# A change to a kernel

A Trainium2 kernel in Tile. Each change is traced through the code before it is run; then its result is given, and at the end why.

## The inputs

From the reference program:

~~~python
D_MODEL = 2048
BATCH = 1
SEQ = 256
DEPTH = 2
N_MIXERS = 2
N_RWKV = (DEPTH + 1) // 2
N_CONV = DEPTH // 2
HEAD_SIZE = 64
N_HEADS = D_MODEL // HEAD_SIZE
DECAY_LORA = 96
AAA_LORA = 96
VALUE_LORA = 64
GATE_LORA = 256
CONV_WIDTH = 31
FFN_CONV_WIDTH = 3
D_FF = ((8 * D_MODEL // 3 + 127) // 128) * 128
RMS_EPS = 1e-6
LN_EPS = 1e-5
GN_EPS = 64e-5
kernel_name = "rwkv7_conformer_conv_interleaved_adaln"
_first_inputs = setup_inputs
_narrow_inputs = setup_inputs
~~~

The reference program's inputs, by name, type and shape:

~~~text
x: float32 [1, 256, 2048]
c: float32 [1, 2048]
ada_w: float32 [2, 2048, 12288]
ada_b: float32 [2, 12288]
norm_mix_g: float32 [2, 2048]
norm_ffn_g: float32 [2, 2048]
rwkv_mu: float32 [1, 6, 2048]
rwkv_w_rkv: float32 [1, 3, 2048, 2048]
rwkv_w0: float32 [1, 2048]
rwkv_w1: float32 [1, 2048, 96]
rwkv_w2: float32 [1, 96, 2048]
rwkv_a0: float32 [1, 2048]
rwkv_a1: float32 [1, 2048, 96]
rwkv_a2: float32 [1, 96, 2048]
rwkv_v0: float32 [0, 2048]
rwkv_v1: float32 [0, 2048, 64]
rwkv_v2: float32 [0, 64, 2048]
rwkv_g1: float32 [1, 2048, 256]
rwkv_g2: float32 [1, 256, 2048]
rwkv_k_k: float32 [1, 2048]
rwkv_k_a: float32 [1, 2048]
rwkv_r_k: float32 [1, 32, 64]
rwkv_lnx_g: float32 [1, 2048]
rwkv_lnx_b: float32 [1, 2048]
rwkv_w_o: float32 [1, 2048, 2048]
conv_w_pw1: float32 [1, 2048, 4096]
conv_b_pw1: float32 [1, 4096]
conv_w_dw: float32 [1, 31, 2048]
conv_b_dw: float32 [1, 2048]
conv_ln_g: float32 [1, 2048]
conv_ln_b: float32 [1, 2048]
conv_w_pw2: float32 [1, 2048, 2048]
conv_b_pw2: float32 [1, 2048]
ffn_w_up: float32 [2, 2048, 11008]
ffn_w_dw: float32 [2, 3, 5504]
ffn_b_dw: float32 [2, 5504]
ffn_w_down: float32 [2, 5504, 2048]
final_norm_g: float32 [2048]
~~~

## The kernel

This version passes the check below. Parts that the changes do not touch are left out, as marked.

~~~python
# ... lines 1 to 3 stand in the diff
import concourse.bass as bass
import concourse.tile as tile
from concourse import mybir
from concourse._compat import with_exitstack
F32 = mybir.dt.float32
F32R = mybir.dt.float32r
AF = mybir.ActivationFunctionType
ALU = mybir.AluOpType
PSUM = bass.MemoryType.PSUM
DRAM = bass.MemoryType.DRAM
P = 128
T = 256
C = 2048
KT = C // P
F = 5504
FT = F // P
PARTS = ((0, 15), (15, 29), (29, FT))
SLOT = 260
L = 64
NC_ = T // L
DL = 96
# ... lines 25 to 33 stand in the diff
    ("gam_mix", 2 * KT), ("gam_ffn", 2 * KT), ("gam_fin", KT),
    ("ada_b", 2 * 6 * KT), ("c", KT), ("mu", 6 * KT),
    ("w0", KT), ("a0", KT), ("k_k", KT), ("k_a", KT), ("r_k", KT),
    ("lnx_g", KT), ("lnx_b", KT),
    ("b_pw1", 2 * KT), ("w_cdw", 31 * KT), ("b_cdw", KT), ("cln_g", KT), ("cln_b", KT), ("b_pw2", KT),
    ("w_fdw", 2 * 3 * FT), ("b_fdw", 2 * FT),
]
POFF = {}
_o = 0
# ... lines 43 to 46 left out
_CCOLS = [("ident", P), ("bones", P), ("cen", P), ("ones", P), ("bo32", 32), ("sel", P),
          ("strict", T), ("incl", 2 * L), ("smask", T), ("eps", 4), ("e4", 1)]
COFF = {}
_o = 0
for _n, _w in _CCOLS:
    COFF[_n] = (_o, _w)
    _o += _w
NCC = _o
@with_exitstack
def trunk_kernel(ctx: ExitStack, tc: tile.TileContext, a, out):
    nc = tc.nc
    cp = ctx.enter_context(tc.tile_pool(name="cp", bufs=1))
    pool = ctx.enter_context(tc.tile_pool(name="pool", bufs=1))
# ... lines 60 to 83 stand in the diff
        nc.vector.tensor_tensor(out=o, in0=x, in1=y, op=ALU.add)
    def vsub(o, x, y):
        nc.vector.tensor_tensor(out=o, in0=x, in1=y, op=ALU.subtract)
    def vmul(o, x, y):
        nc.vector.tensor_tensor(out=o, in0=x, in1=y, op=ALU.mult)
    def stt(o, x, s, y, op0=ALU.mult, op1=ALU.add):
        nc.vector.scalar_tensor_tensor(out=o, in0=x, scalar=s, in1=y, op0=op0, op1=op1)
    def act(o, i, func=AF.Identity, bias=0.0, scale=1.0):
        nc.scalar.activation(out=o, in_=i, func=func, bias=bias, scale=scale)
# ... lines 93 to 97 left out
    def K(n):
        o, w = COFF[n]
        return cst[:, o:o + w]
    def pc(n, i=0, w=1):
        return par[:, POFF[n] + i:POFF[n] + i + w]
    ident, bones, cen, ones, bo32, sel = (K(n) for n in ("ident", "bones", "cen", "ones", "bo32", "sel"))
    strict = K("strict").rearrange("p (c t) -> p c t", c=NC_)
    incl = K("incl").rearrange("p (c t) -> p c t", c=2)
    eps_rms, eps_ln, eps_gn = (K("eps")[:, i:i + 1] for i in range(3))
# ... lines 107 to 110 left out
    nkk_c = cp.tile([P, KT], F32, name="nkk_c")
    oka = cp.tile([P, KT], F32, name="oka")
    plc = cp.tile([P, KT, NC_], F32, name="plc")
    def mod(l, piece, f):
        return md[l][:, piece * KT + f:piece * KT + f + 1]
    def ada(l, piece, f):
        r = raw_tile()
        nc.sync.dma_start(out=r, in_=a["ada"][l, piece, f])
        for q in range(2):
            s = slice(q * C // 2, (q + 1) * C // 2)
            nc.vector.tensor_tensor_reduce(
                out=r[:, s], in0=r[:, s], in1=cb[:, s], scale=1.0,
                scalar=mod(l, piece, f) if q else pc("ada_b", (l * 6 + piece) * KT + f),
                op0=ALU.mult, op1=ALU.add, accum_out=mod(l, piece, f))
        if piece in (1, 4):
            g = "gam_mix" if piece == 1 else "gam_ffn"
            j = 0 if piece == 1 else KT
            stt(geff[l][:, j + f:j + f + 1], mod(l, piece, f), 1.0, pc(g, l * KT + f), ALU.add, ALU.mult)
    jobs = []
    def bg(n):
        for _ in range(min(n, len(jobs))):
            ada(*jobs.pop(0))
    def split_w(r, k0, k1, step=1024, eng=None):
        w = (k1 - k0) * P
        hi = pool.tile([P, 1024], F32R, tag="hi", bufs=3, name=nm("hi"))
        v = r[:, k0 * P:k1 * P]
        lo = pool.tile([P, 1024], F32R, tag="lo", bufs=3, name=nm("lo"))
        for o in range(0, w, step):
            s = slice(o, min(w, o + step))
            nc.scalar.copy(hi[:, s], v[:, s])
            (eng or nc.vector).tensor_tensor(out=lo[:, s], in0=v[:, s], in1=hi[:, s], op=ALU.subtract)
        return hi, lo
    def mm_pair(acc, hi, lo, j, x, first, last, wide):
        c = slice(j * P, (j + 1) * P)
        if wide:
            nc.tensor.matmul(acc, lhsT=hi[:, c], rhs=x.rearrange("p a t -> p (a t)"), start=first, stop=False)
        else:
            nc.tensor.matmul(acc[:, :T], lhsT=hi[:, c], rhs=x[:, 0, :], start=first, stop=False)
            nc.tensor.matmul(acc[:, :T], lhsT=hi[:, c], rhs=x[:, 1, :], start=False, stop=False)
        nc.tensor.matmul(acc[:, :T], lhsT=lo[:, c], rhs=x[:, 0, :], start=False, stop=last)
    def load_w(src):
        w = src.shape[-1]
# ... lines 153 to 162 stand in the diff
            for k in range(k0, k1):
                for acc, (hi, lo) in zip(accs, sp):
                    mm_pair(acc, hi, lo, k - k0, ops[k], k == 0, k == n - 1, wide)
# ... lines 166 to 174 stand in the diff
        return acc
    def split_x(src, o):
        nc.scalar.copy(o[:, 0, :], src)
        vsub(o[:, 1, :], src, o[:, 0, :])
    def evac(acc, o):
        t = t1()
        nc.scalar.copy(t, acc[:, T:])
        vadd(o, acc[:, :T], t)
    def sq_acc(st, x):
        s = t1()
        act(s, x, AF.Square)
        if st[0] is None:
            st[0] = s
# ... lines 188 to 194 stand in the diff
        r = t1()
        nc.vector.reciprocal(r, s)
        return r
    hs = [slot() for _ in range(KT // 2)]
    def hv(f):
        return hs[f // 2][:, f % 2, :T]
    for i in range(KT // 2):
        nc.sync.dma_start(out=hs[i][:, :, :T], in_=a["xT"][:, 2 * i:2 * i + 2, :])
# ... lines 203 to 207 left out
    nc.vector.tensor_scalar(out=omu, in0=pc("mu", 0, 6 * KT), scalar1=-1.0, scalar2=1.0, op0=ALU.mult, op1=ALU.add)
    nc.vector.tensor_scalar(out=nkk_c, in0=pc("k_k", 0, KT), scalar1=-1.0, scalar2=None, op0=ALU.mult)
    nc.vector.tensor_scalar(out=oka, in0=pc("k_a", 0, KT), scalar1=-1.0, scalar2=1.0, op0=ALU.mult, op1=ALU.add)
    def xmix(n, f, t):
        act(t, hv(f), scale=omu[:, n * KT + f:n * KT + f + 1])
        stt(t[:, 1:T], hv(f)[:, 0:T - 1], pc("mu", n * KT + f), t[:, 1:T])
    tw = cp.tile([P, T], F32, name="tw")
    ta = cp.tile([P, T], F32, name="ta")
    tg = cp.tile([P, 2, T], F32, name="tg")
# ... lines 217 to 225 stand in the diff
        nc.sync.dma_start(out=lw, in_=a["lw1"][f])
        pa = ps("y")
        for q in range(2):
            r = raw_tile()
            nc.sync.dma_start(out=r, in_=a["ada_s"][f, q])
            for k in range(8):
                g, kk = k % 4, 8 * q + k
                nc.tensor.matmul(pa[32 * g:32 * g + 32, :T], lhsT=cc[:, kk, :], rhs=r[:, k * T:(k + 1) * T],
                                 start=kk < 4, stop=kk >= 12, skip_group_check=True)
        rk = load_w(a["w_k"][f])
        sb = t1()
        nc.scalar.copy(sb, pa[:, :T])
        for j in range(2):
            nc.tensor.matmul(pa[:, 256 + j:257 + j], lhsT=sb[:, j * P:(j + 1) * P], rhs=K("e4"), start=True, stop=True, skip_group_check=True)
        for j in range(2):
            piece = 1 - j
            vadd(mod(0, piece, f), pa[:, 256 + j:257 + j], pc("ada_b", piece * KT + f))
        stt(geff[0][:, f:f + 1], mod(0, 1, f), 1.0, pc("gam_mix", f), ALU.add, ALU.mult)
        ahead[f] = (lw, rk)
    ada_s(0)
    for f in range(KT):
        lwv, rk = ahead.pop(f)
        vmul(hv(f), hv(f), rstd)
        act(hv(f), hv(f), bias=mod(0, 0, f), scale=geff[0][:, f:f + 1])
# ... lines 250 to 252 left out
        x1 = t1()
        xmix(1, f, x1)
        o = slot(F32R)
        split_x(x1, o)
        xk.append(o)
        for k0 in range(0, KM, KM // 2):
            hi, lo = split_w(rk, k0, k0 + KM // 2)
            for m in range(k0, k0 + KM // 2):
                c = slice((m - k0) * P, (m - k0 + 1) * P)
                d = kps[m // 2][:, (m % 2) * T:(m % 2) * T + T]
                nc.tensor.matmul(d, lhsT=hi[:, c], rhs=o[:, 0, :], start=s and m % 2 == 0, stop=False, skip_group_check=True)
                nc.tensor.matmul(d, lhsT=hi[:, c], rhs=o[:, 1, :], start=False, stop=False, skip_group_check=True)
                nc.tensor.matmul(d, lhsT=lo[:, c], rhs=o[:, 0, :], start=False, stop=e, skip_group_check=True)
        xm = [t1() for _ in range(3)]
        for j, n in enumerate((3, 4, 5)):
            xmix(n, f, xm[j])
        nc.tensor.matmul(lwa[:DL, :T], lhsT=lwv[:, 0:DL], rhs=xm[0], start=s, stop=e, skip_group_check=True)
# ... lines 270 to 296 stand in the diff
    dT = dp.tile([P, 2, 32, 32], F32, name="dT")
    dTn = dp.tile([P, 32, 32], F32, name="dTn")
    hrs = [slice(h * L, h * L + L) for h in range(2)]
# ... lines 300 to 389 stand in the diff
        for b in range(2):
            m = Xm[b][:, :s * n].rearrange("p (j t) -> p j t", j=s)
            vmul(m, X[b][:, :s, s:s + 1].to_broadcast(sh), X[b][:, s:s + 1, s + 1:].to_broadcast(sh))
# ... lines 393 to 436 stand in the diff
            for b in range(2):
# ... lines 438 to 474 stand in the diff
            for h in range(2):
                r0, r1 = slice(h * L, h * L + 32), slice(h * L + 32, h * L + 64)
                nc.tensor.matmul(py[r1, c * 32:c * 32 + 32], lhsT=n21[r0, c, h, :], rhs=tn[r0, c, :], start=True, stop=True, skip_group_check=True)
# ... lines 478 to 550 stand in the diff
            for j in range(2):
# ... lines 552 to 558 stand in the diff
            act(yc, yc, bias=pc("lnx_b", f), scale=pc("lnx_g", f))
            vadd(yc, yc, bv)
# ... lines 561 to 605 stand in the diff
    xs = [None] * (KT // 2)
    def xview(f):
        return xs[f // 2][:, f % 2, :T]
    bg(99)
    st = [None]
    waccs = linears([a["w_o"][f] for f in range(3)], yo)
    for f in range(KT):
        if f % 2 == 0:
            xs[f // 2] = slot()
            nc.sync.dma_start(out=xs[f // 2][:, :, :T], in_=a["xT"][:, f:f + 2, :])
        ada(0, 2, f)
        acc = waccs[f] if f < 3 else linear(a["w_o"][f], yo)
        t = t1()
        act(t, acc[:, T:], scale=mod(0, 2, f))
        stt(t, acc[:, :T], mod(0, 2, f), t)
        vadd(xview(f), xview(f), t)
        sq_acc(st, xview(f))
    def norm_operand(l, which, st, keep=None):
        rstd = rstd_of(st)
        res = []
        for f in range(KT):
            if keep is None:
                t = t1()
            else:
                if f % 2 == 0:
                    kp = slot()
                t = kp[:, f % 2, :T]
                keep.append(t)
            vmul(t, xview(f), rstd)
            act(t, t, bias=mod(l, 3 * which, f), scale=geff[l][:, which * KT + f:which * KT + f + 1])
            o = slot(F32R)
            split_x(t, o)
            res.append(o)
        return res
    def ffn(l, st):
        ops = norm_operand(l, 1, st)
        nst = [None]
        up = lambda f: a["w_up"][l, f]
        first = linears([up(0), up(FT), up(1)], ops)
        owed = [0.0]
        def pace(x):
            owed[0] += x
            bg(int(owed[0]))
            owed[0] -= int(owed[0])
        for f0, f1 in PARTS:
            hid = []
            for f in range(f0, f1):
                pgt = first[2 * f] if f < 2 else linear(up(f), ops)
                g = t1()
                evac(pgt, g)
                cacc = t1()
                wc = POFF["w_fdw"] + (l * FT + f) * 3
                act(cacc, g, bias=pc("b_fdw", l * FT + f), scale=par[:, wc + 2:wc + 3])
                for d in (1, 2):
                    stt(cacc[:, d:], g[:, :T - d], par[:, wc + 2 - d:wc + 3 - d], cacc[:, d:])
                act(cacc, cacc, AF.Silu)
                pvl = first[1] if f == 0 else linear(up(FT + f), ops)
                v = t1()
                evac(pvl, v)
                vmul(cacc, cacc, v)
                o = slot(F32R)
                split_x(cacc, o)
                hid.append(o)
                pace(1.25)
            for f in range(KT):
                acc = linear(a["w_dn"][l, f][:, f0 * P:f1 * P], hid)
                t = t1()
                act(t, acc[:, T:], scale=mod(l, 5, f))
                stt(t, acc[:, :T], mod(l, 5, f), t)
                vadd(xview(f), xview(f), t)
                if f1 == FT:
                    sq_acc(nst, xview(f))
                pace(0.58)
        bg(99)
        return nst
    jobs += [(0, 5, f) for f in range(KT)]
    for p0 in (0, 3):
        for f in range(KT):
            jobs += [(1, p0 + 1, f), (1, p0, f)]
# ... lines 685 to 698 stand in the diff
        o = ds[f][:, 0, :]
        act(o, u, bias=pc("b_cdw", f), scale=par[:, wc + 30:wc + 31])
# ... lines 701 to 709 stand in the diff
        nc.tensor.matmul(psum, lhsT=ones, rhs=ds[f], start=f == 0, stop=f == KT - 1)
    mean, var, r = t1(), t1(), t1()
    act(mean, psum[:, :T], scale=1.0 / C)
    vmul(var, mean, mean)
    stt(var, psum[:, T:], 1.0 / C, var, ALU.mult, ALU.subtract)
    nc.vector.tensor_scalar(out=var, in0=var, scalar1=0.0, scalar2=None, op0=ALU.max)
    act(var, var, AF.Sqrt, bias=eps_ln)
    nc.vector.reciprocal(r, var)
    vmul(mean, mean, r)
    cops = []
    for f in range(KT):
        t = ds[f][:, 0, :]
        vmul(t, t, r)
        vsub(t, t, mean)
        act(t, t, AF.Silu, bias=pc("cln_b", f), scale=pc("cln_g", f))
        o = slot(F32R)
        split_x(t, o)
        cops.append(o)
    st = [None]
    first = linears([a["w_pw2"][f] for f in range(3)], cops, wide=False)
    for f in range(KT):
        ada(1, 2, f)
        acc = first[f] if f < 3 else linear(a["w_pw2"][f], cops, wide=False)
        t = t1()
        act(t, acc[:, :T], bias=pc("b_pw2", f))
        stt(xview(f), t, mod(1, 2, f), xview(f))
# ... lines 736 to 739 left out
    for f in range(KT):
        stt(xview(f), xview(f), pc("gam_fin", f), rstd, ALU.mult, ALU.mult)
        if f % 2:
            nc.sync.dma_start(out=out[:, f - 1:f + 1, :], in_=xs[f // 2][:, :, :T])
def _consts():
# ... lines 745 to 749 left out
    blk = (i[:, None] // L == i[None, :] // L).astype(np.float32)
    put("ident", np.eye(P))
    put("bones", blk)
    put("cen", np.eye(P) - blk / L)
    put("ones", np.ones((P, P)))
    b32 = np.zeros((P, 32))
    b32[:L, 0] = 1
    b32[L:, 1] = 1
    put("bo32", b32)
    sel = np.zeros((P, P))
    for g in range(4):
        sel[32 * g, :L] = 1
        sel[32 * g + 1, L:] = 1
    put("sel", sel)
    s, t = (i % L)[:, None], np.arange(L)[None, :]
    strict, incl = (t > s), (t >= s)
    put("strict", np.tile(strict[:, None], (1, NC_, 1)))
    put("incl", np.tile(incl[:, None], (1, 2, 1)))
    put("smask", np.tile((np.arange(T) % L != 0)[None], (P, 1)))
# ... lines 769 to 777 left out
def _layout(i):
# ... lines 779 to 784 left out
    parts = {
        "gam_mix": _cols(i["norm_mix_g"]), "gam_ffn": _cols(i["norm_ffn_g"]), "gam_fin": _cols(i["final_norm_g"]),
        "ada_b": _cols(i["ada_b"]), "c": _cols(i["c"]), "mu": _cols(i["rwkv_mu"][0]),
        "w0": _cols(i["rwkv_w0"]), "a0": _cols(i["rwkv_a0"]), "k_k": _cols(i["rwkv_k_k"]), "k_a": _cols(i["rwkv_k_a"]),
        "r_k": _cols(i["rwkv_r_k"].reshape(1, C)), "lnx_g": _cols(i["rwkv_lnx_g"]), "lnx_b": _cols(i["rwkv_lnx_b"]),
# ... lines 790 to 803 left out
    d["w_k"] = c(i["rwkv_w_rkv"][0, 1][:, :KM * P]).reshape(KT, P, KM * P)
# ... lines 805 to 807 left out
    d["w_rkv"] = np.stack([_pack(w) for w in i["rwkv_w_rkv"][0]])
# ... lines 809 to 814 left out
def kernel(**inputs):
    import concourse.bacc as _bacc
    from concourse.bass_utils import run_bass_kernel_spmd as _run
# ... lines 818 to 826 left out
~~~

## The check

Each version is built for the chip and then run in the instruction-level simulator with its race detector on. The run must end, and the outputs must be finite and agree with the reference within bounds. A version can fail by a data race, a semaphore race, a deadlock, NaN or inf, wrong values, a read of memory that it has not written, or a refusal by the build. The simulator fills memory that was never written with NaN and refuses most reads of bytes that still belong to an earlier tile. Tile gives a tile its slot at its first write; tiles of one tag take their slots in the order in which the code first writes them, while other ready work may be reordered; a deadlock over slots is found when the kernel is built.

## Change 1, to the kernel above

~~~diff
--- before.py
+++ after.py
@@ -1,3 +1,4 @@
+import heapq
 import math
 from contextlib import ExitStack
 import numpy as np
@@ -25,9 +26,25 @@
 RMS_EPS = 1e-6
 LN_EPS = 1e-5
 GN_EPS = 64e-5
-PREP_AT = 1
-V_TO = 8
-GN_AT = 4
+NS = 44
+NT = 26
+V0 = 8
+RP = 1
+PL = 10
+VL = 3
+RS = (1, 1)
+RG1 = 0
+VPOOL = 1
+SQI = 1
+NF = 4
+PD = 14.6
+PU = 1.4
+BG_K = 1
+BG_G = 2
+BGT = 8.0
+VS = 0.42
+V1 = 0.0
+VP = 1.0
 KM = 10
 KAPPA = math.exp(-0.5)
 _PCOLS = [
@@ -60,24 +77,25 @@
     pp = ctx.enter_context(tc.tile_pool(name="pp", bufs=1, space=PSUM))
     dp = ctx.enter_context(tc.tile_pool(name="dp", bufs=1, space=DRAM))
     cnt = [0]
+    SQ = (nc.sync, nc.gpsimd, nc.scalar)[SQI]
     def nm(s):
         cnt[0] += 1
         return f"{s}_{cnt[0]}"
     def slot(dt=F32):
         if dt == F32R:
-            return pool.tile([P, 2, T], F32R, tag="s2", bufs=40, name=nm("s"))
-        return pool.tile([P, 2, SLOT], F32, tag="s2", bufs=40, name=nm("s"))
+            return pool.tile([P, 2, T], F32R, tag="s2", bufs=NS, name=nm("s"))
+        return pool.tile([P, 2, SLOT], F32, tag="s2", bufs=NS, name=nm("s"))
     def slot512():
         return slot().rearrange("p a t -> p (a t)")[:, :2 * T]
     def t1():
-        return pool.tile([P, T], F32, tag="t1", bufs=12, name=nm("t"))
+        return pool.tile([P, T], F32, tag="t1", bufs=NT, name=nm("t"))
     def raw_tile():
         return pool.tile([P, 2048], F32, tag="raw", bufs=4, name=nm("raw"))
-    PB = {"mm": 2, "g": 2, "c": 2, "y": 2}
+    PB = {"mm": 1, "g": 3, "c": 2, "y": 2}
     cyc = [0]
     def ps(tag=None):
         if tag is None:
-            tag = ("mm", "g", "c", "y")[cyc[0] % 4]
+            tag = ("mm", "g", "c", "g", "y", "g", "c", "y")[cyc[0] % 8]
             cyc[0] += 1
         return pp.tile([P, 512], F32, tag=tag, bufs=PB[tag], name=nm("ps"))
     def vadd(o, x, y):
@@ -153,10 +171,11 @@
         r = raw_tile()
         nc.sync.dma_start(out=r[:, :w], in_=src)
         return r
-    def linears(srcs, ops, tag=None, wide=True, eng=None):
+    def linears(srcs, ops, tag=None, wide=True, eng=None, raws=None):
         n = len(ops)
-        accs = [ps(tag) for _ in srcs]
-        raws = [load_w(s) for s in srcs]
+        if raws is None:
+            raws = [load_w(s) for s in srcs]
+        accs = [ps(tag) for _ in raws]
         for k0 in range(0, n, 8):
             k1 = min(n, k0 + 8)
             sp = [split_w(r, k0, k1, eng=eng) for r in raws]
@@ -166,9 +185,8 @@
         return accs
     def linear(src, ops, tag=None, wide=True, eng=None):
         return linears([src], ops, tag, wide, eng)[0]
-    def linear_native(src, hs32, tag=None):
+    def linear_native(r, hs32, tag=None):
         acc = ps(tag)
-        r = load_w(src)
         n = len(hs32)
         for k in range(n):
             nc.tensor.matmul(acc[:, :T], lhsT=r[:, k * P:(k + 1) * P], rhs=hs32[k], start=k == 0, stop=k == n - 1)
@@ -188,7 +206,7 @@
         else:
             vadd(st[0], st[0], s)
     def rstd_of(st):
-        p = ps("c")
+        p = ps("g")
         nc.tensor.matmul(p[:, :T], lhsT=ones, rhs=st[0], start=True, stop=True)
         s = t1()
         act(s, p[:, :T], AF.Sqrt, bias=eps_rms, scale=1.0 / C)
@@ -217,9 +235,9 @@
     cc = slot512().rearrange("p (k m) -> p k m", k=KT)
     nc.gpsimd.memset(cc, 0.0)
     act(cc[:, :, 0:1], pc("c", 0, KT).unsqueeze(2), AF.Silu)
-    kps = [ps(t) for t in ("mm", "mm", "g", "g", "c")]
+    kps = [ps(t) for t in ("mm", "g", "g", "g", "c")]
     lwa, lg = ps("c"), ps("y")
-    xk, kt = [], []
+    xk, xr, xv32, xvp, kt = [], [], [], [], []
     ahead = {}
     def ada_s(f):
         lw = slot().rearrange("p a t -> p (a t)")[:, :448]
@@ -270,27 +288,23 @@
         nc.tensor.matmul(lwa[:DL, T:], lhsT=lwv[:, DL:2 * DL], rhs=xm[1], start=False, stop=e, skip_group_check=True)
         nc.tensor.matmul(lg[:, :T], lhsT=lwv[:, 2 * DL:2 * DL + P], rhs=xm[2], start=s, stop=e, skip_group_check=True)
         nc.tensor.matmul(lg[:, T:], lhsT=lwv[:, 2 * DL + P:2 * DL + 2 * P], rhs=xm[2], start=False, stop=e, skip_group_check=True)
+        x0 = t1()
+        xmix(0, f, x0)
+        o = slot(F32R)
+        split_x(x0, o)
+        xr.append(o)
+        if f % 2 == 0:
+            xvp.append(slot())
+        xv32.append(xvp[-1][:, f % 2, :T])
+        xmix(2, f, xv32[f])
     act(tw[:DL], lwa[:DL, :T], AF.Tanh)
     nc.scalar.copy(ta[:DL], lwa[:DL, T:])
     act(tg.rearrange("p a t -> p (a t)"), lg, AF.Sigmoid)
-    ktp = [slot() for _ in range(KM // 2)]
-    for j in range(KM // 2):
-        nc.scalar.copy(ktp[j][:, :, :T], kps[j].rearrange("p (a t) -> p a t", a=2))
-        kt += [ktp[j][:, 0, :T], ktp[j][:, 1, :T]]
+    for m in range(KM):
+        kt.append(t1())
+        nc.scalar.copy(kt[m], kps[m // 2][:, (m % 2) * T:(m % 2) * T + T])
     for f in range(KT):
         jobs += [(0, 4, f), (0, 3, f)]
-    def mix_operand(n):
-        res = []
-        for f in range(KT):
-            t = t1()
-            xmix(n, f, t)
-            o = slot(F32R)
-            split_x(t, o)
-            res.append(o)
-        return res
-    pslots = [slot() for _ in range(KT // 2)]
-    def pv(f):
-        return pslots[f // 2][:, f % 2, :].rearrange("p (c t) -> p c t", c=NC_)
     dAR = dp.tile([KT, P, NC_, 2, L], F32, name="dAR")
     dBK = dp.tile([KT, P, NC_, 2, L], F32, name="dBK")
     dN = dp.tile([P, 2, 32, 32], F32, name="dN")
@@ -300,90 +314,132 @@
     def ch(v):
         return v.rearrange("p (c t) -> p c t", c=NC_)
     for f in range(KM, KT):
-        acc = linear(a["w_rkv"][1, f], xk, "mm", wide=False)
-        if f % 2 == 0:
-            ktp.append(slot())
-        kt.append(ktp[-1][:, f % 2, :T])
+        acc = linear(a["w_rkv"][1, f], xk, ("mm", "y")[f % 2], wide=False)
+        kt.append(t1())
         nc.scalar.copy(kt[f], acc[:, :T])
-    xr, xrp = [], []
-    for f in range(KT):
-        if f % 2 == 0:
-            xrp.append(slot())
-        xr.append(xrp[-1][:, f % 2, :T])
-        xmix(0, f, xr[f])
+        bg(BG_K)
+    pslots = []
+    def pv(f):
+        return pslots[f // 2][:, f % 2, :].rearrange("p (c t) -> p c t", c=NC_)
+    rw, rdone = {}, set()
+    def r_load(f):
+        if f in rdone or f >= KT:
+            return
+        rdone.add(f)
+        rw[f] = load_w(a["w_rkv"][0, f])
     def r_tile(f):
-        acc = linear_native(a["w_rkv"][0, f], xr, "mm")
+        r_load(f)
+        acc = linears(None, xr, ("c", "y")[f % 2], False, None, [rw.pop(f)])[0]
         vmul(pv(f)[:, :, 1:L + 1], ch(acc[:, :T]), pv(f)[:, :, 1:L + 1])
         nc.sync.dma_start(out=dAR[f, :, :, 1, :], in_=pv(f)[:, :, 1:L + 1])
-    for gq in range(4):
-        fs = range(4 * gq, 4 * gq + 4)
-        sg, av, sqs = {}, {}, {}
+    def step_a(f, rn2, sg):
+        g = f % 4
+        pb = ps("g")
+        nc.tensor.matmul(pb[:, :T], lhsT=sel[32 * g:32 * g + 32], rhs=rn2[32 * g:32 * g + 32], start=True, stop=True)
+        cum = t1()
+        nc.vector.tensor_tensor_scan(out=cum, data0=K("smask"), data1=sg, initial=0.0, op0=ALU.mult, op1=ALU.add)
+        if f % 2 == 0:
+            pslots.append(slot())
+        pf = pv(f)
+        nc.gpsimd.memset(pf[:, :, 0:1], 1.0)
+        act(pf[:, :, 1:L + 1], ch(cum), AF.Exp, scale=-KAPPA)
+        act(cum, cum, AF.Exp, scale=KAPPA)
+        nc.gpsimd.tensor_copy(plc[:, f, :], pf[:, :, L:L + 1].rearrange("p c o -> p (c o)"))
+        nk = t1()
+        stt(nk, kt[f], nkk_c[:, f:f + 1], pb[:, :T], ALU.mult, ALU.mult)
+        return cum, nk
+    def step_b(f, pi, nk, av):
+        pf = pv(f)
+        an, bk = slot(), slot512()
+        bk = bk.rearrange("p (c j t) -> p c j t", c=NC_, j=2)
+        At, Nt = an[:, 0, :T], an[:, 1, :T]
+        Bt, Kt = bk[:, :, 0, :], bk[:, :, 1, :]
+        ap = t1()
+        vmul(ap, av, pi)
+        act(av, av, bias=oka[:, f:f + 1], scale=pc("k_a", f))
+        vmul(ch(At), ch(nk), pf[:, :, 0:L])
+        stt(Bt, ch(nk), -1.0, ch(ap), ALU.mult, ALU.mult)
+        pg = ps("g")
+        for c in range(NC_):
+            for hr in hrs:
+                cs = slice(c * L, c * L + L)
+                nc.tensor.matmul(pg[hr, cs], lhsT=Bt[hr, c], rhs=At[hr, cs], start=True, stop=True, skip_group_check=True)
+        kp = t1()
+        vmul(kp, kt[f], av)
+        vmul(Kt, ch(kp), ch(pi))
+        nc.sync.dma_start(out=dAR[f, :, :, 0, :], in_=ch(At))
+        nc.sync.dma_start(out=dBK[f], in_=bk)
+        return Nt, pg
+    def step_c(f, Nt, pg):
+        vmul(Nt, pg[:, :T], K("strict"))
+        for h in range(2):
+            for b in range(2):
+                r0 = h * L + b * 32
+                nc.sync.dma_start(
+                    out=dN[f * 8 + h * 4:f * 8 + h * 4 + 4, b].rearrange("c s t -> s c t"),
+                    in_=ch(Nt)[r0:r0 + 32, :, b * 32:b * 32 + 32])
+    rnext, vraw = [0], {}
+    def r_more(n):
+        for _ in range(n):
+            if rnext[0] < KT:
+                for q in range(RP):
+                    r_load(rnext[0] + q)
+                r_tile(rnext[0])
+                rnext[0] += 1
+    for gh in range(2):
+        fs = range(8 * gh, 8 * gh + 8)
+        sg, av, sqs, rn2 = {}, {}, {}, {}
         for f in fs:
             sqs[f] = t1()
             act(sqs[f], kt[f], AF.Square, scale=pc("k_k", f))
+            if f % 4 == 3:
+                psn = ps("y")
+                for i in range(4):
+                    nc.tensor.matmul(psn[32 * i:32 * i + 32, :T], lhsT=bo32, rhs=sqs[f - 3 + i], start=True, stop=True, skip_group_check=True)
+                rn = t1()
+                act(rn, psn[:, :T], AF.Sqrt)
+                nc.vector.tensor_scalar(out=rn, in0=rn, scalar1=1e-12, scalar2=None, op0=ALU.max)
+                rn2[f // 4] = t1()
+                nc.vector.reciprocal(rn2[f // 4], rn)
+        for f in fs:
             l2 = pool.tile([P, T], F32, tag="l2", bufs=2, name=nm("l2"))
             nc.sync.dma_start(out=l2[:DL], in_=a["lw2"][f])
-            pw = ps("c")
+            pw = ps("g")
             nc.tensor.matmul(pw[:, :T], lhsT=l2[:DL, 0:P], rhs=tw[:DL], start=True, stop=True, skip_group_check=True)
             nc.tensor.matmul(pw[:, T:], lhsT=l2[:DL, P:2 * P], rhs=ta[:DL], start=True, stop=True, skip_group_check=True)
             sa = slot()
             sg[f], av[f] = sa[:, 0, :T], sa[:, 1, :T]
             act(sg[f], pw[:, :T], AF.Sigmoid, bias=pc("w0", f))
             act(av[f], pw[:, T:], AF.Sigmoid, bias=pc("a0", f))
-        psn = ps("y")
-        for f in fs:
-            g = f % 4
-            nc.tensor.matmul(psn[32 * g:32 * g + 32, :T], lhsT=bo32, rhs=sqs[f], start=True, stop=True, skip_group_check=True)
-        rn = t1()
-        act(rn, psn[:, :T], AF.Sqrt)
-        nc.vector.tensor_scalar(out=rn, in0=rn, scalar1=1e-12, scalar2=None, op0=ALU.max)
-        rn2 = t1()
-        nc.vector.reciprocal(rn2, rn)
-        for f in fs:
-            g = f % 4
-            pb = ps("y")
-            nc.tensor.matmul(pb[:, :T], lhsT=sel[32 * g:32 * g + 32], rhs=rn2[32 * g:32 * g + 32], start=True, stop=True)
-            cum = t1()
-            nc.vector.tensor_tensor_scan(out=cum, data0=K("smask"), data1=sg[f], initial=0.0, op0=ALU.mult, op1=ALU.add)
-            pf = pv(f)
-            nc.gpsimd.memset(pf[:, :, 0:1], 1.0)
-            act(pf[:, :, 1:L + 1], ch(cum), AF.Exp, scale=-KAPPA)
-            pi = t1()
-            act(pi, cum, AF.Exp, scale=KAPPA)
-            nc.gpsimd.tensor_copy(plc[:, f, :], pf[:, :, L:L + 1].rearrange("p c o -> p (c o)"))
-            nk = t1()
-            stt(nk, kt[f], nkk_c[:, f:f + 1], pb[:, :T], ALU.mult, ALU.mult)
-            an, bk = slot(), slot512()
-            bk = bk.rearrange("p (c j t) -> p c j t", c=NC_, j=2)
-            At, Nt = an[:, 0, :T], an[:, 1, :T]
-            Bt, Kt = bk[:, :, 0, :], bk[:, :, 1, :]
-            vmul(ch(At), ch(nk), pf[:, :, 0:L])
-            ap = t1()
-            vmul(ap, av[f], pi)
-            stt(Bt, ch(nk), -1.0, ch(ap), ALU.mult, ALU.mult)
-            act(av[f], av[f], bias=oka[:, f:f + 1], scale=pc("k_a", f))
-            vmul(ap, kt[f], av[f])
-            vmul(Kt, ch(ap), ch(pi))
-            pg = ps("g")
-            for c in range(NC_):
-                for hr in hrs:
-                    cs = slice(c * L, c * L + L)
-                    nc.tensor.matmul(pg[hr, cs], lhsT=Bt[hr, c], rhs=At[hr, cs], start=True, stop=True, skip_group_check=True)
-            vmul(Nt, pg[:, :T], K("strict"))
-            nc.sync.dma_start(out=dAR[f, :, :, 0, :], in_=ch(At))
-            nc.sync.dma_start(out=dBK[f], in_=bk)
-            for h in range(2):
-                for b in range(2):
-                    r0 = h * L + b * 32
-                    nc.sync.dma_start(
-                        out=dN[f * 8 + h * 4:f * 8 + h * 4 + 4, b].rearrange("c s t -> s c t"),
-                        in_=ch(Nt)[r0:r0 + 32, :, b * 32:b * 32 + 32])
-    for f in range(3):
-        r_tile(f)
-    X = [pool.tile([P, 32, 32], F32, tag="big", bufs=4, name=nm("X")) for _ in range(2)]
+        if gh:
+            r_more(RG1)
+        sa_, sb_ = {}, {}
+        for i, f in enumerate(fs):
+            if i == 0:
+                sa_[f] = step_a(f, rn2[f // 4], sg[f])
+            if i < 7:
+                sa_[f + 1] = step_a(f + 1, rn2[(f + 1) // 4], sg[f + 1])
+            sb_[f] = step_b(f, *sa_.pop(f), av[f])
+            if i:
+                step_c(f - 1, *sb_.pop(f - 1))
+            if i % RS[gh] == RS[gh] - 1:
+                r_more(1)
+            if gh == 0 and i % 3 == 2:
+                bg(BG_G)
+        if gh:
+            for f in range(VL):
+                vraw[f] = load_w(a["w_rkv"][2, f])
+        step_c(fs[-1], *sb_.pop(fs[-1]))
+    X = raw_tile()
+    X = [X[:, b * 1024:(b + 1) * 1024].rearrange("p (s t) -> p s t", s=32) for b in range(2)]
     for b in range(2):
-        nc.sync.dma_start(out=X[b], in_=dN[:, b])
+        SQ.dma_start(out=X[b], in_=dN[:, b])
     Xm = [slot512(), slot512()]
+    vt = {}
+    def v_tile(f):
+        acc = linear_native(vraw.pop(f) if f in vraw else load_w(a["w_rkv"][2, f]), xv32, ("c", "y")[f % 2])
+        vt[f] = t1()
+        nc.scalar.copy(vt[f], acc[:, :T])
     def inv_step(s):
         n = 31 - s
         sh = [P, s, n]
@@ -393,44 +449,64 @@
         for b in range(2):
             m = Xm[b][:, :s * n].rearrange("p (j t) -> p j t", j=s)
             vadd(X[b][:, :s, s + 1:], X[b][:, :s, s + 1:], m)
+    ld = {}
+    tts = [slot512().rearrange("p (c t) -> p c t", c=NC_) for _ in range(4)]
+    aris = [[slot512().rearrange("p (c j t) -> p c j t", c=NC_, j=2) for _ in range(2)] for _ in range(4)]
+    for t in tts:
+        nc.gpsimd.memset(t, 0.0)
+    for p in aris:
+        for h in range(2):
+            nc.gpsimd.memset(p[h][hrs[1 - h]], 0.0)
+    def prep_load(f):
+        ari = aris[f % 4]
+        bk = slot512().rearrange("p (c j t) -> p c j t", c=NC_, j=2)
+        for h, hr in enumerate(hrs):
+            nc.sync.dma_start(out=ari[h][hr], in_=dAR[f, hr])
+        nc.sync.dma_start(out=bk[hrs[0]], in_=dBK[f, hrs[0]])
+        nc.sync.dma_start(out=bk[hrs[1], :, 1, :], in_=dBK[f, hrs[1], :, 0, :])
+        nc.sync.dma_start(out=bk[hrs[1], :, 0, :], in_=dBK[f, hrs[1], :, 1, :])
+        ld[f] = (ari, bk)
     for s in range(1, 31):
         inv_step(s)
-        if s % 2 == 0 and s < 28:
-            r_tile(2 + s // 2)
+        if s in (PL, PL + 4):
+            prep_load((s - PL) // 4)
+        if s % NF == 1:
+            if rnext[0] < KT:
+                r_more(1)
+            elif len(vt) < V0:
+                v_tile(len(vt))
+    r_more(KT)
+    xv = []
+    for f in range(KT):
+        xv.append(slot(F32R))
+        split_x(xv32[f], xv[f])
+    while len(vt) < V0:
+        v_tile(len(vt))
     for b in range(2):
-        nc.gpsimd.memset(X[b].rearrange("p s t -> p (s t)")[:, ::33], 1.0)
-        nc.sync.dma_start(out=dT[:, b], in_=X[b])
+        nc.vector.memset(X[b].rearrange("p s t -> p (s t)")[:, ::33], 1.0)
+        SQ.dma_start(out=dT[:, b], in_=X[b])
     for q in range(2):
         xt = slot512().rearrange("p (a b) -> p a b", a=16)
         nc.vector.tensor_copy(xt, X[0][:, :, 16 * q:16 * q + 16].rearrange("p s t -> p t s"))
-        nc.sync.dma_start(out=dTn[:, 16 * q:16 * q + 16], in_=xt)
-    xv = mix_operand(2)
-    yo = [None] * KT
+        SQ.dma_start(out=dTn[:, 16 * q:16 * q + 16], in_=xt)
     def small(tag, w, bufs):
         return pool.tile([P, w], F32, tag=tag, bufs=bufs, name=nm(tag))
+    st_, bvs, ycs, sqs, yop = {}, {}, {}, {}, []
+    yo = [None] * KT
+    VE = [nc.gpsimd if VPOOL else nc.vector]
     def v_gen(f):
         acc = ps("mm")
         r = load_w(a["w_rkv"][2, f])
+        yield 0
         for k0 in range(0, KT, 8):
-            hi, lo = split_w(r, k0, k0 + 8, 512)
+            hi, lo = split_w(r, k0, k0 + 8, 512, VE[0])
             for k in range(k0, k0 + 8):
-                mm_pair(acc, hi, lo, k - k0, xv[k], k == 0, k == KT - 1, True)
-                yield 0.337
-        vt[f] = small("vt", T, 3)
-        evac(acc, vt[f])
-    def prep_gen(f):
-        by = bys[f] = slot()
-        v = vt[f]
-        ari = pool.tile([P, 2, NC_, 2, L], F32, tag="big", bufs=4, name=nm("ari"))
-        bk = slot512().rearrange("p (c j t) -> p c j t", c=NC_, j=2)
-        for h, hr in enumerate(hrs):
-            nc.gpsimd.memset(ari[hrs[1 - h], h], 0.0)
-            nc.sync.dma_start(out=ari[hr, h], in_=dAR[f, hr])
-        nc.sync.dma_start(out=bk[hrs[0]], in_=dBK[f, hrs[0]])
-        nc.sync.dma_start(out=bk[hrs[1], :, 1, :], in_=dBK[f, hrs[1], :, 0, :])
-        nc.sync.dma_start(out=bk[hrs[1], :, 0, :], in_=dBK[f, hrs[1], :, 1, :])
-        tt = slot512().rearrange("p (c t) -> p c t", c=NC_)
-        nc.gpsimd.memset(tt, 0.0)
+                mm_pair(acc, hi, lo, k - k0, xv[k], k == 0, k == KT - 1, False)
+                yield VS
+        vt[f] = t1()
+        nc.scalar.copy(vt[f], acc[:, :T])
+    def prep_load2(f):
+        tt = tts[f % 4]
         tn = pool.tile([P, NC_, 32], F32, tag="tn", bufs=3, name=nm("tn"))
         for h in range(2):
             rows = slice(f * 8 + h * 4, f * 8 + h * 4 + 4)
@@ -438,37 +514,35 @@
                 r0 = h * L + b * 32
                 nc.sync.dma_start(out=tt[r0:r0 + 32, :, r0:r0 + 32], in_=dT[rows, b].rearrange("c s t -> s c t"))
             nc.sync.dma_start(out=tn[h * L:h * L + 32], in_=dTn[rows].rearrange("c s t -> s c t"))
+        ld[f] += (tt, tn)
+    def load_gen(f):
+        if f not in ld:
+            prep_load(f)
+        prep_load2(f)
+        yield 0
+    def prep_gen(f):
+        ari, bk, tt, tn = ld.pop(f)
+        v = vt.pop(f)
         gr = slot512().rearrange("p (h c t) -> p h c t", h=2, c=NC_)
         tk = slot512().rearrange("p (h c t) -> p h c t", h=2, c=NC_)
         uv = slot512().rearrange("p (c h t) -> p c h t", c=NC_, h=2)
-        sv = slot512().rearrange("p (c h t) -> p c h t", c=NC_, h=2)
         n21 = pool.tile([P, NC_, 2, 32], F32, tag="n21", bufs=2, name=nm("n21"))
-        for h, hr in enumerate(hrs):
-            nc.gpsimd.memset(sv[hr, 0, h, :], 0.0)
-        st_[f] = (by, ari, tt, gr, tk, uv, sv)
-        pvt = ps("g")
-        for h, hr in enumerate(hrs):
-            orow = hrs[1 - h]
-            for c in range(NC_):
-                cs = slice(c * L, c * L + L)
-                nc.tensor.matmul(pvt[orow, cs], lhsT=v[:, cs], rhs=cen[:, hr], start=True, stop=True, skip_group_check=True)
-                if c % 2:
-                    yield 0.25
-            nc.scalar.copy(uv[orow, :, h, :], ch(pvt[orow, :T]))
-            nc.gpsimd.tensor_copy(sv[orow, :, h, :], uv[orow, :, h, :])
+        st_[f] = (ari, tt, gr, tk, uv)
+        yield 0
         for c in range(NC_):
             pg = ps("g")
             pgv = pg[:, :T].rearrange("p (h j t) -> p h j t", h=2, j=2)
             bkc = bk[:, c].rearrange("p j t -> p (j t)")
-            nc.tensor.matmul(pg[:, :T], lhsT=bkc, rhs=ari[:, :, c].rearrange("p h j t -> p h (j t)"), start=True, stop=True, skip_group_check=True)
+            for h in range(2):
+                nc.tensor.matmul(pg[:, h * P:(h + 1) * P], lhsT=bkc, rhs=ari[h][:, c].rearrange("p j t -> p (j t)"), start=True, stop=True, skip_group_check=True)
             nc.tensor.matmul(pg[:, T:T + P], lhsT=bkc, rhs=ident, start=True, stop=True, skip_group_check=True)
             nc.scalar.copy(n21[:, c], pgv[:, :, 0, 32:64])
             for h in range(2):
                 orow = hrs[1 - h]
-                vmul(ari[orow, h, c, 0, :], pgv[orow, h, 0, :], strict[orow, 0, :])
+                vmul(ari[h][orow, c, 0, :], pgv[orow, h, 0, :], strict[orow, 0, :])
             vmul(gr[:, :, c, :], pgv[:, :, 1, :], incl)
             nc.scalar.copy(tk[:, :, c, :], pg[:, T:T + P].rearrange("p (h t) -> p h t", h=2))
-            yield 0.65
+            yield PU
         py = ps("g")
         ysb = pool.tile([P, NC_, 32], F32, tag="ysb", bufs=3, name=nm("ys"))
         for c in range(NC_):
@@ -478,73 +552,87 @@
         for h in range(2):
             r1 = slice(h * L + 32, h * L + 64)
             nc.scalar.copy(ysb[r1].rearrange("p c t -> p (c t)"), py[r1, :P])
-        yield 0.5
         rk = t1()
         for h, hr in enumerate(hrs):
-            stt(ch(rk)[hr], ari[hr, h, :, 1, :], pc("r_k", f)[hr], bk[hr, :, 1 - h, :], ALU.mult, ALU.mult)
-        pbn = ps("g")
-        nc.tensor.matmul(pbn[:, :T], lhsT=bones, rhs=rk, start=True, stop=True)
-        vmul(by[:, 0, :T], pbn[:, :T], v)
-        yield 0.43
+            stt(ch(rk)[hr], ari[h][hr, :, 1, :], pc("r_k", f)[hr], bk[hr, :, 1 - h, :], ALU.mult, ALU.mult)
+        yield PU
+        pvt = ps("g")
+        for h, hr in enumerate(hrs):
+            orow = hrs[1 - h]
+            for c in range(NC_):
+                cs = slice(c * L, c * L + L)
+                nc.tensor.matmul(pvt[orow, cs], lhsT=v[:, cs], rhs=cen[:, hr], start=True, stop=True, skip_group_check=True)
+        for h, hr in enumerate(hrs):
+            orow = hrs[1 - h]
+            nc.scalar.copy(uv[orow, :, h, :], ch(pvt[orow, :T]))
+        yield PU
+        py = ps("g")
         for c in range(NC_):
             for h in range(2):
                 r0, r1 = slice(h * L, h * L + 32), slice(h * L + 32, h * L + 64)
-                nc.tensor.matmul(py[r0, 256 + c * 32:256 + c * 32 + 32], lhsT=ysb[r1, c, :], rhs=tt[r1, c, r1], start=True, stop=True, skip_group_check=True)
+                nc.tensor.matmul(py[r0, c * 32:c * 32 + 32], lhsT=ysb[r1, c, :], rhs=tt[r1, c, r1], start=True, stop=True, skip_group_check=True)
         for h in range(2):
             r0 = slice(h * L, h * L + 32)
-            nc.vector.tensor_copy(tt[r0, :, h * L + 32:h * L + 64], py[r0, 256:256 + P].rearrange("p (c t) -> p c t", c=NC_))
-        yield 0.5
-    def chain_gen(f):
-        by, ari, tt, gr, tk, uv, sv = st_.pop(f)
-        psy = ps("y")
-        pch = ps("c")
+            nc.vector.tensor_copy(tt[r0, :, h * L + 32:h * L + 64], py[r0, :P].rearrange("p (c t) -> p c t", c=NC_))
+        yield PU
+        pbn = ps("g")
+        nc.tensor.matmul(pbn[:, :T], lhsT=bones, rhs=rk, start=True, stop=True)
+        bvs[f] = t1()
+        vmul(bvs[f], pbn[:, :T], v)
+        yield 0
+    def chain_gen(f, dt):
+        ari, tt, gr, tk, uv = st_.pop(f)
+        psy, pch = ps("y"), ps("c")
         for c in range(NC_):
-            wc, uc = slice(c * P, c * P + L), slice(c * P + L, c * P + P)
+            o = c * P
+            wc, uc = slice(o, o + L), slice(o + L, o + P)
+            cs = slice(c * L, c * L + L)
             for h, hr in enumerate(hrs):
-                nc.tensor.matmul(pch[hr, wc], lhsT=ari[:, h, c, 0, :], rhs=sv[:, c, h, :], start=True, stop=True, skip_group_check=True)
+                kr = slice(0, P) if c else hrs[1 - h]
+                nc.tensor.matmul(pch[hr, wc], lhsT=ari[h][kr, c, 0, :], rhs=uv[kr, c, h, :], start=True, stop=True, skip_group_check=True)
+            if c == NC_ - 1 and f + 4 < KT:
+                for h in range(2):
+                    nc.gpsimd.memset(ari[h][hrs[1 - h], :, 0, :], 0.0)
             W = small("W", L, 4)
             nc.vector.tensor_copy(W, pch[:, wc])
-            yield
+            if c:
+                for h, hr in enumerate(hrs):
+                    nc.tensor.matmul(psy[hr, cs], lhsT=uv[:, c, h, :], rhs=ari[h][:, c, 1, :], start=True, stop=False, skip_group_check=True)
+            if 0 < c < NC_ - 1:
+                Sp = pool.tile([P, 2, L], F32, tag="Sp", bufs=3, name=nm("Sp"))
+                act(Sp, uv[:, c], scale=plc[:, f, c:c + 1])
+            yield dt
             nc.tensor.matmul(pch[:, uc], lhsT=tt[:, c, :], rhs=W, start=True, stop=True, skip_group_check=True)
             for h, hr in enumerate(hrs):
                 nc.scalar.copy(uv[hr, c, h, :], pch[hr, uc])
-            yield
+            yield dt
             if c < NC_ - 1:
                 for h, hr in enumerate(hrs):
                     nc.tensor.matmul(pch[hr, wc], lhsT=tk[:, h, c, :], rhs=uv[:, c, h, :], start=True, stop=True, skip_group_check=True)
-                if c:
-                    Sp = pool.tile([P, 2, L], F32, tag="Sp", bufs=2, name=nm("Sp"))
-                    act(Sp, sv[:, c], scale=plc[:, f, c:c + 1])
                 for h, hr in enumerate(hrs):
                     if c:
-                        stt(sv[hr, c + 1, h, :], pch[hr, wc], plc[hr, f, c:c + 1], Sp[hr, h, :])
+                        stt(uv[hr, c + 1, h, :], pch[hr, wc], plc[hr, f, c:c + 1], Sp[hr, h, :])
                     else:
-                        nc.vector.tensor_scalar(out=sv[hr, 1, h, :], in0=pch[hr, wc], scalar1=plc[hr, f, 0:1], scalar2=None, op0=ALU.mult)
-            cs = slice(c * L, c * L + L)
+                        nc.vector.tensor_scalar(out=uv[hr, 1, h, :], in0=pch[hr, wc], scalar1=plc[hr, f, 0:1], scalar2=None, op0=ALU.mult)
             for h, hr in enumerate(hrs):
-                nc.tensor.matmul(psy[hr, cs], lhsT=uv[:, c, h, :], rhs=gr[:, h, c, :], start=True, stop=c == 0, skip_group_check=True)
-                if c:
-                    nc.tensor.matmul(psy[hr, cs], lhsT=sv[:, c, h, :], rhs=ari[:, h, c, 1, :], start=False, stop=True, skip_group_check=True)
-            yield
-        nc.scalar.copy(by[:, 1, :T], psy[:, :T])
+                nc.tensor.matmul(psy[hr, cs], lhsT=uv[:, c, h, :], rhs=gr[:, h, c, :], start=c == 0, stop=True, skip_group_check=True)
+            yield dt
+        ycs[f], sqs[f] = t1(), t1()
+        nc.scalar.copy(ycs[f], psy[:, :T])
+        act(sqs[f], psy[:, :T], AF.Square)
     def gn_gen(fs):
-        sqs = {}
-        for f in fs:
-            sqs[f] = t1()
-            act(sqs[f], bys[f][:, 1, :T], AF.Square)
         pvar = ps("g")
         for f in fs:
             g = f % 4
-            nc.tensor.matmul(pvar[32 * g:32 * g + 32, :T], lhsT=bo32, rhs=sqs[f], start=True, stop=True, skip_group_check=True)
-        rn = t1()
-        act(rn, pvar[:, :T], AF.Sqrt, bias=eps_gn, scale=1.0 / L)
-        rn2 = t1()
-        nc.vector.reciprocal(rn2, rn)
-        yield 0.5
+            nc.tensor.matmul(pvar[32 * g:32 * g + 32, :T], lhsT=bo32, rhs=sqs.pop(f), start=True, stop=True, skip_group_check=True)
+        rn, rn2 = t1(), t1()
+        rows = slice(32 * (fs[0] % 4), 32 * (fs[-1] % 4) + 32)
+        act(rn[rows], pvar[rows, :T], AF.Sqrt, bias=eps_gn[rows], scale=1.0 / L)
+        nc.vector.reciprocal(rn2[rows], rn[rows])
+        yield 2 * PU
         for f in fs:
             g = f % 4
-            by = bys.pop(f)
-            bv, yc = by[:, 0, :T], by[:, 1, :T]
+            bv, yc = bvs.pop(f), ycs.pop(f)
             g2 = pool.tile([P, 2, P], F32, tag="l2", bufs=2, name=nm("g2"))
             nc.sync.dma_start(out=g2, in_=a["lg2"][f])
             pgt = ps("g")
@@ -552,7 +640,7 @@
                 nc.tensor.matmul(pgt[:, :T], lhsT=g2[:, j, :], rhs=tg[:, j, :], start=j == 0, stop=j == 1)
             gt = t1()
             nc.scalar.copy(gt, pgt[:, :T])
-            yield 0.86
+            yield PU
             pb = ps("g")
             nc.tensor.matmul(pb[:, :T], lhsT=sel[32 * g:32 * g + 32], rhs=rn2[32 * g:32 * g + 32], start=True, stop=True)
             vmul(yc, yc, pb[:, :T])
@@ -561,45 +649,32 @@
             if f % 2 == 0:
                 yop.append(slot())
             vmul(yop[-1][:, f % 2, :T], yc, gt)
-            yield 0.43
-    def drive(chain, fills):
-        bud = [0.0] * len(fills)
-        live = [True] * len(fills)
-        def adv(i):
-            c = next(fills[i][0], None)
-            if c is None:
-                live[i] = False
-            else:
-                bud[i] -= c
-        if chain is not None:
-            for j, _ in enumerate(chain):
-                for i, (g, tot, at, to) in enumerate(fills):
-                    if j >= at:
-                        bud[i] += tot / (to - at)
-                    while live[i] and bud[i] > 0:
-                        adv(i)
-        while any(live):
-            for i in range(len(fills)):
-                if live[i]:
-                    adv(i)
-    def both(gens):
-        for _ in gens[0]:
-            next(gens[1], None)
-            yield
-        next(gens[1], None)
-    bys, vt, st_, yop = {}, {}, {}, []
-    NP = KT // 2
-    for i in range(NP + 2):
-        fills = []
-        if 0 <= i - 1 < NP:
-            fills += [(prep_gen(f), 6.5, PREP_AT, 12) for f in (2 * i - 2, 2 * i - 1)]
-        if i < NP:
-            fills += [(v_gen(2 * i), 5.4, 0, V_TO), (v_gen(2 * i + 1), 5.4, V_TO, 12)]
-        if i >= 4 and i % 2 == 0:
-            fills.append((gn_gen(range(2 * i - 8, 2 * i - 4)), 5.7, GN_AT, 12))
-        drive(both([chain_gen(2 * i - 4), chain_gen(2 * i - 3)]) if i >= 2 else None, fills)
-        bg(4)
-    drive(None, [(gn_gen(range(KT - 4, KT)), 0, 0, 1)])
+            yield PU
+    def bg_gen(n, dt):
+        for _ in range(n):
+            bg(1)
+            yield dt
+    heap, seq = [], [0]
+    def at(t, g):
+        heapq.heappush(heap, (t, seq[0], g))
+        seq[0] += 1
+    for f in range(KT):
+        at((f - 1) * PD, load_gen(f))
+        at(f * PD, prep_gen(f))
+        at((f + 1) * PD + 0.3 + (f % 2) * PD / 12, ("chain", f))
+    for i, f in enumerate(range(V0, KT)):
+        at((V1 + i * VP) * PD, v_gen(f))
+    for fs in ((0, 1, 2, 3), (4, 5, 6, 7), (8, 9, 10, 11), (12, 13), (14, 15)):
+        at((fs[-1] + 3) * PD + 3.0, gn_gen(fs))
+    at(0, bg_gen(99, BGT))
+    with tc.manual_schedule(engines={mybir.EngineType.PE}):
+        while heap:
+            t, _, g = heapq.heappop(heap)
+            if isinstance(g, tuple):
+                g = chain_gen(g[1], PD / 6)
+            d = next(g, None)
+            if d is not None:
+                at(t + d, g)
     for f in range(KT):
         yo[f] = slot(F32R)
         split_x(yop[f // 2][:, f % 2, :T], yo[f])
@@ -685,14 +760,14 @@
     st = ffn(0, st)
     ops = norm_operand(1, 0, st)
     ds = []
-    psum = ps("y")
+    psum = ps("c")
     tags = ("mm", "g")
     for f in range(KT):
         pa = linear(a["w_pw1"][f], ops, "mm", wide=False, eng=nc.gpsimd)
         pg = linear(a["w_pw1"][KT + f], ops, "g", wide=False, eng=nc.gpsimd)
         s = t1()
         act(s, pg[:, :T], AF.Sigmoid, bias=pc("b_pw1", KT + f))
-        u = ps("c")[:, :T]
+        u = ps("y")[:, :T]
         stt(u, pa[:, :T], pc("b_pw1", f), s, ALU.add, ALU.mult)
         wc = POFF["w_cdw"] + f * 31
         ds.append(slot()[:, :, :T])
@@ -701,9 +776,9 @@
         for d in range(1, 31):
             stt(o[:, d:], u[:, :T - d], par[:, wc + 30 - d:wc + 31 - d], o[:, d:])
         if f == 0:
-            pm = ps("y")
+            pm = ps("g")
             nc.tensor.matmul(pm[:, :T], lhsT=ones, rhs=o, start=True, stop=True)
-            ref = small("vt", T, 3)
+            ref = t1()
             act(ref, pm[:, :T], scale=1.0 / P)
         vsub(o, o, ref)
         act(ds[f][:, 1, :], o, AF.Square)
~~~

### Trace

1. The diff, hunk by hunk.
- Import and constants: `heapq`; NS=44, NT=26, PD=14.6, PU=1.4, VS=0.42 and others.
- Pools: `s2` 40→44, `t1` 12→26, PSUM `mm` 2→1, `g` 2→3, new tag cycle.
- `linears` takes `raws`; `linear_native` takes a loaded tile; `rstd_of` uses `g`.
- First loop: `xr`, `xvp` built beside `xk`; `kt` moves to `t1`.
- K, R and gram steps: `step_a`, `step_b`, `step_c`, `r_more`.
- Inversion: `X` is the two halves of a `raw` tile, DMAs on gpsimd; fixed `tts` and `aris`; V tiles.
- Prep, chain, gn: `sv` merged into `uv`; heap order with manual PE order.
- Conv phase: `psum` in `c`, `u` in `y`, `pm` in `g`, `ref` in `t1`.

2. SBUF bytes per partition. Pool: s2 44×2080=91520, t1 26×1024=26624, raw 32768, hi and lo 24576, l2 2048, W 1024, Sp 1536, tn 1536, ysb 1536, n21 2048; sum 185216. Constants: cst 1317×4=5268, par 1432×4=5728, cb 8192 (shape inferred), md 768, geff 256, omu 384, nkk_c and oka 128, plc 256, tw, ta, tg 4096; sum 25076. Total 210292 against the about 208 KiB that the Trainium skill's SBUF page gives as usable. About 2500 bytes remain; `big` (16384) and `vt` (3072) are gone. Some declarations are left out. The net change is +8320+14336+512−16384−3072 = +3712.

3. PSUM: 1+3+2+2 = 8 banks. Do long holders starve a tag? `kps` takes mm, g, g, g, c; `lwa` c; `lg` y, leaving one y bank for the `pa` tiles. `rstd_of` evidently precedes `kps` (its call is in a left-out part). In the conv phase `psum` holds one c bank while pa, pg, u and pm use mm, g, y, g. The three `first` tiles are consumed before later tiles of their tags are needed. Nothing starves.

4. Is `s2` short in the first loop? At f=15: hs 1, xk 16, xr 16, xvp 8, cc 1, lw 1 = 43. At f=14, with lw looked ahead: 1+15+15+8+1+2 = 42. `hv(f)` has no reader after iteration f, since `mix_operand` and the separate `xr` loop are gone. 44 suffice.

5. `s2` in the gram phase, gh=1, i=1: xr 16, xvp 8, pslots at most 6, sa 7, an and bk 4 = 41. Inversion end: xvp 8, Xm 2, tts 4, aris 8, bk 2, xv 16 = 40. Both fit.

6. `t1` in the gram phase, gh=0: kt 16, rn2 2, two pairs (cum, nk) 4, ap and kp 2 = 24. While the squares are made: 16 + 4 squares + rn + rn2, the four squares released by the `psn` matmuls. Under 26.

7. Order of `pv(f)`. `r_tile` overwrites columns 1..64, while `step_b` reads `pf[:, :, 0:L]`. With RS=(1,1), trip i runs `step_b(f)` and then `r_more(1)`, so rnext equals f. Trip 0 does tile 0, trip 7 tile 7, gh=1 tiles 8 to 15. `plc` is copied in `step_a`, earlier still. The negative-exponent result overwrites `cum` only after `pf` has read it.

8. g banks there: pg(f−1) until `step_c`, pb(f+1), pg(f): three at once, exactly the pool.

9. Raw slots: three `vraw` plus `X` make 4. All r tiles are done (rnext=16), so s=1 runs `v_tile(0)`, which frees one; `v_tile(3)` can load. s=1,5,...,29 give eight V tiles, V0=8. `[:, ::33]` on a 1024-wide view hits 32 diagonal elements. The gpsimd DMAs keep fp32 on both sides.

10. Does any matmul read unwritten `uv`? At c=0 `kr = hrs[1 - h]` confines the read to V rows, written by `nc.scalar.copy(uv[orow, :, h, :], ...)`. At c≥1 state rows come from the previous trip's `uv[hr, c + 1, h, :]`. `Sp` and the psy state matmul stand before `nc.scalar.copy(uv[hr, c, h, :], pch[hr, uc])`, so they read the state, not U. `tk` and `gr` then read U with V, as formerly. No garbage enters.

11. psy accumulation. For c≥1 the state matmul has `start=True`, then the `gr` matmul has `start=c == 0`, false. The start clears bits over bank × written quadrants, not data, per the Trainium skill's PSUM page. The two h write different quadrant pairs, and the chunk's own columns have their bits set before the add. Earlier chunks' data stay and get no further adds. Sums are right.

12. Are the fixed `aris` zero where prep needs it? Opposite rows of j=1 are never written after the first memset. Opposite rows of j=0 get `vmul` in prep and are cleared at c=3 by `nc.gpsimd.memset(ari[h][hrs[1 - h], :, 0, :], 0.0)`, after that chunk's pch matmuls. Every f+4<KT has it. The later psy reads touch j=1 only.

13. Reuse of slot f%4 in trace order. `load_gen(f+4)` runs at (f+3)PD. Chain f starts at (f+1)PD+0.3, or 1.22 later for odd f; its last ari read and memset come at +1.5PD, its last tt read at +1.67PD, at most (f+2.67)PD+1.5 < (f+3)PD. Tile therefore sees the old readers first. For tt, only diagonal blocks and the upper off-diagonal block are rewritten; the rest stays zero.

14. y and c banks with two chains. Chain f+2 may tie in time with the tail of chain f and be popped first. Its pch is written at once, but chain f read its own pch last a stage earlier. Its psy is first written two yields later, after `nc.scalar.copy(ycs[f], psy[:, :T])`. No cycle over slots with PE in order.

15. Heap-phase counts. `s2` near 7PD: xv 16, tts 4, aris 8, chains 5 and 6 with 3 each, prep 7's 3, bk 2, yop 2 = 41; chain 4's matmul operands were last read before 7PD. `t1` just before gn at 6PD+3: vt 8, bvs 6, ycs 4, sqs 4 = 22; later at most about 24. `Sp` has 3 buffers for two live. The single mm bank: each `v_gen` takes about 6.7 of 14.6.

16. Names and readiness. V tile 8+i is made from i·PD, popped at (8+i)PD. `gn_gen` for last f starts at (f+3)PD+3, the odd chain ends at (f+3)PD+1.52, so `sqs` and `ycs` exist. The pairs (12,13) and (14,15) use rows 0:64 and 64:128, and only those are read. `ld[f] += (tt, tn)` is legal on a tuple, seq breaks heap ties. `manual_schedule` itself is not printed.

17. Weighing. No fault was found. The riskiest new access is `uv` holding state, then U; it closes by `kr = slice(0, P) if c else hrs[1 - h]` and by the state reads standing before the U copy. What remains is the narrow SBUF margin and a possible slot cycle under manual PE order. The forecast is that the version passes.

Verdict before the run: it passes the check (chance of passing: 77 in 100).

### Result

The version passed the check.

## Why change 1 passed

A near version read memory that it had not written, or went out of bounds:

~~~text
RuntimeError: Attempt to read data for psum tensor ps_1306_7615 (id: 302) accessed memory that's potentially conflicting with
  - ps_1292_7540 (line 100, id: 297)
~~~

From that version to this one:

~~~diff
--- before.py
+++ after.py
@@ -626,8 +626,8 @@
             g = f % 4
             nc.tensor.matmul(pvar[32 * g:32 * g + 32, :T], lhsT=bo32, rhs=sqs.pop(f), start=True, stop=True, skip_group_check=True)
-        rn = t1()
-        act(rn, pvar[:, :T], AF.Sqrt, bias=eps_gn, scale=1.0 / L)
-        rn2 = t1()
-        nc.vector.reciprocal(rn2, rn)
+        rn, rn2 = t1(), t1()
+        rows = slice(32 * (fs[0] % 4), 32 * (fs[-1] % 4) + 32)
+        act(rn[rows], pvar[rows, :T], AF.Sqrt, bias=eps_gn[rows], scale=1.0 / L)
+        nc.vector.reciprocal(rn2[rows], rn[rows])
         yield 2 * PU
         for f in fs:
~~~

The easiest place to break is the last two groups in `gn_gen`. The change splits the final four tiles into `(12, 13), (14, 15)`, while `pvar = ps("g")` is filled only by matmuls into `pvar[32 * g:32 * g + 32, :T]` with `g = f % 4`. The group (12, 13) therefore writes partitions 0 to 63, and (14, 15) writes 64 to 127. The other half of the bank still belongs to an earlier tile.

`rows = slice(32 * (fs[0] % 4), 32 * (fs[-1] % 4) + 32)` gives 0:64 and 64:128, and both `act(rn[rows], pvar[rows, :T], ...)` and `nc.vector.reciprocal(rn2[rows], rn[rows])` stay inside it. The later `sel` matmul reads only `rn2[32 * g:32 * g + 32]`, so no unset row is used.

The near version differs only there: it reads all of `pvar[:, :T]`. Its message reports a read of `ps_1306_7615` in memory that still belongs to `ps_1292_7540`. That the pair is a two-tile `pvar` and the previous user of its bank is likely; the message gives only tile names. The deciding rule, that the simulator refuses most reads of bytes that still belong to an earlier tile, comes from the check and the message. For the chip (not run), the unused rows of `rn2` would never reach a result.

The trace in hindsight. The forecast was right. Step 16 decided it: the pairs "use rows 0:64 and 64:128, and only those are read", which is what the near version violates. Step 17 named `uv` as the riskiest access instead; that did not break here.

Step 14 is false in "read its own pch last a stage earlier": the last read is the U copy after 10 yields, and the tie with chain f+2 falls after 12, so it is two stages. Step 7 misnames the result that overwrites `cum`: `act(cum, cum, AF.Exp, scale=KAPPA)` has the positive scale, and the negative one goes to `pf`; the order it states holds.

The pass settles the doubts of step 17 about the SBUF margin and a slot cycle under manual order. Step 2 rested on the inferred shape of `cb`, step 3 on an unprinted `rstd_of` call, and step 16 left `manual_schedule` unprinted.

To carry over. When a loop over full groups is split into smaller ones that fill only some partition blocks of a PSUM tile, check that every later whole-tile read is narrowed to the blocks that this group's matmuls wrote.
